# A change to a kernel

A Trainium2 kernel in Tile for eight cores. Each change is traced through the code before it is run; then its result is given, and at the end why.

## The inputs

From the reference program:

~~~python
D_MODEL = 1024
BATCH = 1
SEQ = 512
DEPTH = 2
N_MIXERS = 4
EPS = 1e-6
D_FF = 2816
REL_BUCKETS = 32
REL_MAX_DIST = 2048
REL_HEADS = 8
A_HEADS = 8
A_HEAD_DIM = D_MODEL // A_HEADS
IDX_HEADS = 8
IDX_DIM = 64
TOPK_MAX = 256
Q_BLOCK = 128
A_SPLITS = (D_MODEL, 2 * D_MODEL, 3 * D_MODEL,
            3 * D_MODEL + IDX_HEADS * IDX_DIM,
            3 * D_MODEL + IDX_HEADS * IDX_DIM + IDX_DIM)
A_IN = 3 * D_MODEL + IDX_HEADS * IDX_DIM + IDX_DIM + IDX_HEADS
B_CHUNK = 128
B_HALF = 3 * D_MODEL
B_GROUPS = 8
C_KERNEL = 31
D_PAIRS = ((128, 1), (512, 4), (2048, 16))
D_NGROUPS = len(D_PAIRS)
D_HEADS = 8
D_HEAD_DIM = 64
D_BLOCK = 128
D_SPAN = D_BLOCK * max(dil for _, dil in D_PAIRS)
D_IN = 3 * D_NGROUPS * D_HEADS * D_HEAD_DIM
D_OUT = D_HEADS * D_HEAD_DIM
kernel_name = "hybrid_interleaved_dsa_gmlp_conv_dilated"
_drawn_inputs = setup_float32
def setup_float32(seed: int = 0) -> dict:
    key = jax.random.key(0)
    ks = jax.random.split(key, 32)
    nrm = lambda k, shape, s: jax.random.normal(k, shape, jnp.float32) * s
    nA, nB, nC, nD = n_uses(0), n_uses(1), n_uses(2), n_uses(3)
    D = D_MODEL
    return {
        "x": nrm(ks[0], (BATCH, SEQ, D), 1.0),
        "norm_g": 1.0 + nrm(ks[1], (DEPTH, 3, D), 0.05),
        "final_g": 1.0 + nrm(ks[2], (D,), 0.05),
        "ffn_w_in": nrm(ks[3], (DEPTH, 2, D, 2 * D_FF), D ** -0.5),
        "ffn_w_out": nrm(ks[4], (DEPTH, 2, D_FF, D), D_FF ** -0.5),
        "rel_table": nrm(ks[5], (REL_BUCKETS, REL_HEADS), 0.5),
        "a_w_in": nrm(ks[6], (nA, D, A_IN), D ** -0.5),
        "a_w_out": nrm(ks[7], (nA, D, D), D ** -0.5),
        "b_w_in": nrm(ks[8], (nB, D, 2 * B_HALF), D ** -0.5),
        "b_b_in": nrm(ks[9], (nB, 2 * B_HALF), 0.02),
        "b_ln_g": 1.0 + nrm(ks[10], (nB, B_HALF), 0.05),
        "b_ln_b": nrm(ks[11], (nB, B_HALF), 0.02),
        "b_w_sp": nrm(ks[12], (nB, B_GROUPS, B_CHUNK, B_CHUNK), B_CHUNK ** -0.5),
        "b_b_sp": 1.0 + nrm(ks[13], (nB, B_GROUPS, B_CHUNK), 0.05),
        "b_w_out": nrm(ks[14], (nB, B_HALF, D), B_HALF ** -0.5),
        "c_w_pw1": nrm(ks[15], (nC, D, 2 * D), D ** -0.5),
        "c_b_pw1": nrm(ks[16], (nC, 2 * D), 0.02),
        "c_w_dw": nrm(ks[17], (nC, C_KERNEL, D), C_KERNEL ** -0.5),
        "c_b_dw": nrm(ks[18], (nC, D), 0.02),
        "c_ln_g": 1.0 + nrm(ks[19], (nC, D), 0.05),
        "c_ln_b": nrm(ks[20], (nC, D), 0.02),
        "c_w_pw2": nrm(ks[21], (nC, D, D), D ** -0.5),
        "c_b_pw2": nrm(ks[22], (nC, D), 0.02),
        "d_w_in": nrm(ks[23], (nD, D, D_IN), D ** -0.5),
        "d_w_out": nrm(ks[24], (nD, D_OUT, D), D_OUT ** -0.5),
    }
def setup_float32(seed=0):
    import zlib
    import numpy as np
    out = dict(_drawn_inputs(seed))
    spreads = {}
    factors = {'b_b_in': 3.843, 'b_ln_g': 3.371, 'b_ln_b': 8.0, 'b_b_sp': 3.186}
    for name, (base, spread) in spreads.items():
        noise = np.random.default_rng([zlib.crc32(name.encode()), seed]).standard_normal(out[name].shape)
        drawn = base * np.exp(spread * noise) if base else spread * noise
        out[name] = __import__('jax').numpy.asarray(drawn.astype(out[name].dtype))
    for name, factor in factors.items():
        out[name] = (out[name] * factor).astype(out[name].dtype)
    return out
def setup_inputs():
    return {k: jnp.asarray(v).astype(jnp.bfloat16) for k, v in setup_float32(0).items()}
~~~

## The kernel

This version passes the check below. Parts that the changes do not touch are left out, as marked.

~~~python
import math
import ml_dtypes
import numpy as np
import concourse.bass as bass
from concourse import mybir
AF = mybir.ActivationFunctionType
ALU = mybir.AluOpType
AX = mybir.AxisListType
BF = mybir.dt.bfloat16
F32 = mybir.dt.float32
C8 = ("core_a", "core_b", "hbm")
G = [list(range(8))]
D = 1024
S = 512
T = 128
NCH = S // T
FF = 352
EPS = 1e-6
NEG = -1e30
REPL = -3e38
def input_shard_spec():
    return {
# ... lines 23 to 32 left out
def _bucket(d):
    d = np.maximum(d, 0)
    df = np.maximum(d, 1).astype(np.float32)
    large = 16 + (np.log(df / np.float32(16)) / np.float32(math.log(2048 / 16)) * np.float32(16)).astype(np.int32)
    large = np.minimum(large, 31)
    return np.where(d < 16, d, large)
def _consts():
    bf = ml_dtypes.bfloat16
    ident = np.eye(128, dtype=np.float32)
# ... lines 42 to 62 left out
def kernel(tc, ins, outs):
# ... lines 64 to 66 left out
    c_main = nc.inline_tensor(cmain, name="c_main")
    c_cm = nc.inline_tensor(ccm, name="c_cm")
    scr = nc.dram_tensor("bias_scr", [1, 640], BF)
    pid = nc.sync.partition_id()
    PE, ACT, DVE, POOL = "PE", "ACT", "DVE", "POOL"
    COL = 0.066 / 128
    class Bk:
        def __init__(self, kind):
            self.kind, self.n, self.tile, self.end = kind, 0, None, 0.0
        def __getitem__(self, i):
            return self.tile[i]
    tasks = []
    class Tk:
        def __init__(self, eng, dur, fn, deps=(), pr=5, take=(), rel=(), lat=0.2, nb=0.0, tab=None):
            self.eng, self.dur, self.fn, self.pr, self.lat, self.nb, self.tab = eng, dur, fn, pr, lat, nb, tab
            self.deps = [d for d in deps if d is not None]
            self.take = [take] if isinstance(take, Bk) else list(take)
            self.rel = [rel] if isinstance(rel, Bk) else list(rel)
            for b in self.rel:
                b.n += 1
            self.kids = []
            self.left = len(self.deps)
            self.done = None
            for d in self.deps:
                d.kids.append(self)
            self.idx = len(tasks)
            tasks.append(self)
    from contextlib import ExitStack
    with ExitStack() as es:
# ... lines 96 to 98 left out
        for i in range(6):
            free["f"].append((0.0, pps.tile([128, 512], F32, name=f"bf{i}")))
        for i in range(2):
            free["b"].append((0.0, pps.tile([128, 8, 128], BF, name=f"bb{i}")))
        def sb(name, shape, dt=BF):
            return pool.tile(shape, dt, name=name)
        def per(name, shape, dt=BF):
            return [sb(f"{name}{c}", shape, dt) for c in range(NCH)]
        xin = sb("xin", [128, NCH, D])
        consts = sb("consts", [128, 1152])
        ident = consts[:, 0:128]
# ... lines 110 to 122 left out
        pend = []
        def pace(inst):
            for d in pend.pop(0)[1]():
                tc.add_manual_dep(d.ins, inst.ins.name, mybir.DependencyInfo(mybir.DependencyClass.Sync, mybir.DependencyReason.DATA), reason="load pacing")
        def ensure(tag):
            while any(t == tag for t, _ in pend):
                pend.pop(0)[1]()
        def load_ffn(l, j, later=True):
            w = sb(f"fwi{l}{j}", [128, 8, 2, FF])
            src = ins["ffn_w_in"]
            fw_in[l, j] = w
            wo = sb(f"fwo{l}{j}", [128, 3, D])
            fw_out[l, j] = wo
            srco = ins["ffn_w_out"]
            def piece_in(k):
                s = src[l, j, k * 128:(k + 1) * 128, :].rearrange("p (g f) -> p g f", g=2)
                return [nc.sync.dma_start(out=w[:, k, :, :], in_=s[:, :, bass.ds(pid * FF, FF)])]
            def piece_out(m):
                n = (128, 128, 96)[m]
                return [nc.sync.dma_start(out=wo[0:n, m, :], in_=srco[l, j, m * 128:m * 128 + n, :])]
            if later:
                pend.extend([((l, j), (lambda k=k: piece_in(k))) for k in range(8)] + [((l, j), (lambda m=m: piece_out(m))) for m in range(3)])
            else:
                return piece_in, piece_out
        pin, pout = load_ffn(0, 0, later=False)
        for k in range(8):
            pin(k)
        nc.sync.dma_start(out=xin[:, 1, :], in_=x[0, 128:256, :])
        for m in range(3):
            pout(m)
        for c in range(2, NCH):
            nc.sync.dma_start(out=xin[:, c, :], in_=x[0, c * 128:(c + 1) * 128, :])
        xown = sb("xown", [128, NCH, 128])
        nc.sync.dma_start(out=xown[:], in_=x[0, :, bass.ds(pid * 128, 128)].rearrange("(c p) d -> p c d", p=128))
        for i, (l, k) in enumerate(((0, 1), (0, 2), (1, 0), (1, 1), (1, 2))):
            nc.sync.dma_start(out=rows2[i:i + 1, :], in_=ng[l, k:k + 1, bass.ds(pid * 128, 128)])
        nc.sync.dma_start(out=rows2[5:6, :], in_=ins["final_g"][:].rearrange("(k p) -> k p", p=128))
        nc.sync.dma_start(out=rows2[6:9, :], in_=ins["b_b_in"][0, bass.ds(pid * 384, 384)].rearrange("(k p) -> k p", p=128))
        nc.sync.dma_start(out=rows2[9:12, :], in_=ins["b_ln_g"][0, :].rearrange("(k p) -> k p", p=128))
        nc.sync.dma_start(out=consts[:, 128:1152], in_=c_main[:, 128:1152])
        rel = sb("rel", [33, 1])
        nc.sync.dma_start(out=rel[0:32, :], in_=ins["rel_table"][:, :])
        aw = ins["a_w_in"]
        wix = sb("wix", [128, 8, 584])
        for q in range(4):
            nc.sync.dma_start(out=wix[:, 2 * q:2 * q + 2, :], in_=aw[0, q * 256:(q + 1) * 256, 3072:3656].rearrange("(k p) c -> p k c", p=128))
        cmt = sb("cmt", [128, 256], F32)
        nc.sync.dma_start(out=cmt[:], in_=c_cm[bass.ds(pid * 128, 128), :])
        wqkv = sb("wqkv", [128, 8, 3, 128])
        for i in range(3):
            nc.sync.dma_start(out=wqkv[:, :, i, :], in_=aw[0, :, bass.ds(pid * 128 + i * D, 128)].rearrange("(k p) c -> p k c", p=128))
        wki2 = sb("wki2", [128, 8, 2, 64])
        awo = sb("awo", [128, D])
        pend.append(("a", lambda: [nc.sync.dma_start(out=awo[:], in_=ins["a_w_out"][0, :, :])]))
        load_ffn(0, 1)
        load_ffn(1, 0)
        bw = sb("bw", [128, 8, 2, 384])
        bwo = sb("bwo", [128, 3, D])
        def piece_b(k):
            s = ins["b_w_in"][0, k * 128:(k + 1) * 128, :].rearrange("p (g f) -> p g f", g=2)
            return [nc.sync.dma_start(out=bw[:, k, :, :], in_=s[:, :, bass.ds(pid * 384, 384)])]
# ... lines 184 to 194 left out
        ones = sb("ones", [128, 128])
# ... lines 196 to 198 left out
        onesf = sb("onesf", [128, 256], F32)
        nc.gpsimd.memset(onesf[:], 1.0)
        nc.gpsimd.memset(rel[32:33, :], NEG)
        xm = sb("xm", [128, 8, 64])
        nc.gpsimd.memset(xm[:, :, 48:64], 0.0)
        cols = sb("cols", [128, 32], F32)
        gcol = cols
        xg = per("xg", [128, 8, 128])
        ss = per("ss", [8, 128])
        ssrow = per("ssrow", [1, 128])
        xb = per("xb", [128, 128])
        sq = per("sq", [128, 128])
        part = per("part", [128, 8, 128])
        yy = per("y", [128, 128])
        hh = per("h", [128, 128], F32)
        msc = per("msc", [128, 1], F32)
        rcol = per("rcol", [128, 1], F32)
        rbf = per("rbf", [128, 1])
        Rt = per("R", [128, 128], F32)
# ... lines 218 to 220 left out
        mine = per("mine", [128, 8, 16])
        streams = [f"c{c}" for c in range(NCH)]
        def copy_any(o, i):
            return lambda e: (nc.scalar.activation(o(), i(), AF.Copy) if e == ACT else nc.vector.tensor_copy(o(), i()))
        def mm_seq(out_fn, lst):
            def f():
                for (o, l, r, st, sp) in lst():
                    nc.tensor.matmul(o, l, r, start=st, stop=sp)
            return f
        def pow_task(dst, src, deps, pr=0):
            return Tk(POOL, 0.5, lambda: nc.gpsimd.tensor_tensor(dst, src, mhalf[:], ALU.pow), deps, pr=pr, lat=0.1)
        def stat(c, dep, need_R):
            b = Bk("f")
            t = Tk(PE, 0.03, lambda: nc.tensor.matmul(b[:, 0:1], ss[c][:], ones[0:8, 0:1], start=True, stop=True), [dep], pr=0, take=b)
            t = Tk(DVE, 0.07, lambda: nc.vector.tensor_scalar(msc[c][:], b[:, 0:1], 1.0 / D, EPS, ALU.mult, ALU.add), [t], pr=0, rel=b)
            r = pow_task(rcol[c][:], msc[c][:], [t])
            if not need_R:
                return r, None
            t = Tk(DVE, 0.07, lambda: nc.vector.tensor_copy(rbf[c][:], rcol[c][:]), [r], pr=0)
            b2 = Bk("f")
            t = Tk(PE, 0.066, lambda: nc.tensor.matmul(b2[:, 0:128], rbf[c][:].to_broadcast([128, 128]), ident, start=True, stop=True), [t], pr=0, take=b2)
            t = Tk(ACT, 0.16, lambda: nc.scalar.activation(Rt[c][:], b2[:, 0:128], AF.Copy), [t], pr=0, rel=b2)
            return r, t
        def proj(c, pr, lhs, rhs, kk, deps):
            ev = []
            for half in range(2):
                b = Bk("f")
                ts = []
                for q in range(2):
                    def f(half=half, q=q, b=b):
                        for n in (2 * q, 2 * q + 1):
                            for m, kp in enumerate(kk):
                                nc.tensor.matmul(b[:, n * 128:(n + 1) * 128], lhs(m, kp, half * 4 + n), rhs(m, kp), start=(m == 0), stop=(m == len(kk) - 1))
                    ts.append(Tk(PE, 256 * COL * len(kk), f, deps if q == 0 else [ts[0]], pr=pr - 0.5, take=b if q == 0 else (), lat=0.2 if q else 0.0))
                ev.append(Tk("ANY", 0.5, copy_any(lambda half=half: part[c][:, 4 * half:4 * half + 4, :], lambda b=b: b[:].rearrange("p (a f) -> p a f", a=4)), [ts[1]], pr=1, rel=b))
            def rs():
                with tc.collective(replica_groups=G, shared_outs=[yy[c][:]], shared_ins=[part[c][:]], sems=1, stream=streams[c]) as cc:
                    i = cc.remote_dma_broadcast_einops(yy[c][:], part[c][:], remote_sem=cc.sems[0], reduce="R p S f -> S p f", op=ALU.add)
                    cc.wait_inc(cc.sems[0], i, acquire=[yy[c][:]], acquire_for_writing=[part[c][:]])
            return Tk(POOL, 0.9, rs, ev, pr=1, lat=2.1)
        def pub(c, dep, scale, gi, with_mine=False, extra=()):
            t = Tk(DVE, 0.2, lambda: nc.vector.scalar_tensor_tensor(hh[c][:], yy[c][:], scale, hh[c][:], ALU.mult, ALU.add), [dep, *extra], pr=0, lat=0.15)
            t1 = Tk(ACT, 0.2, lambda: nc.scalar.activation(sq[c][:], hh[c][:], AF.Square), [t], pr=0)
            t2 = Tk(DVE, 0.2, lambda: nc.vector.tensor_scalar(xb[c][:], hh[c][:], gcol[:, gi:gi + 1], None, ALU.mult), [t], pr=0)
            b = Bk("f")
            t3 = Tk(PE, 0.066, lambda: nc.tensor.matmul(b[0:1, 0:128], ones[:, 0:1], sq[c][:], start=True, stop=True), [t1], pr=0, take=b)
            t4 = Tk(ACT, 0.16, lambda: nc.scalar.activation(ssrow[c][:], b[0:1, 0:128], AF.Copy), [t3], pr=0, rel=b)
            def ag():
                so = [xg[c][:], ss[c][:]]
                if with_mine:
                    so.append(mine[c][:])
                with tc.collective(replica_groups=G, shared_outs=so, sems=len(so), stream=streams[c]) as cc:
                    i = cc.remote_dma_broadcast_einops(xg[c][:], xb[c][:], remote_sem=cc.sems[0], repeat="R p f -> S p R f")
                    cc.wait_inc(cc.sems[0], i, acquire=[xg[c][:]])
                    i = cc.remote_dma_broadcast_einops(ss[c][:], ssrow[c][:], remote_sem=cc.sems[1], repeat="R p f -> S (R p) f")
                    cc.wait_inc(cc.sems[1], i, acquire=[ss[c][:]])
                    if with_mine:
                        i = cc.remote_dma_broadcast_einops(mine[c][:], xb[c][:], remote_sem=cc.sems[2], rearrange="R p (S t) -> S p R t")
                        cc.wait_inc(cc.sems[2], i, acquire=[mine[c][:]])
            return Tk(POOL, 0.6, ag, [t2, t4], pr=1, lat=1.4)
        WID = (128, 128, 96)
        def ffn(c, l, j, pr, xdeps, r, gi, xparts=None, **kw):
            w, wo = fw_in[l, j], fw_out[l, j]
            bg, bu = Bk("f"), Bk("f")
            def part_mm(b, gu, k0, k1):
                def f():
                    ensure((l, j))
                    for k in range(k0, k1):
                        nc.tensor.matmul(b[:, 0:FF], xg[c][:, k, :], w[:, k, gu, :], start=(k == 0), stop=(k == 7))
                return f
            last = None
            lt = [None, None]
            steps = [(gu, q) for gu in range(2) for q in range(2)] if xparts is None else [(gu, q) for q in range(2) for gu in range(2)]
            for (gu, q) in steps:
                dd = [last] + (list(xdeps) if last is None else []) + ([xparts[q]] if xparts is not None else [])
                last = Tk(PE, 4 * FF * COL, part_mm(bg if gu == 0 else bu, gu, 4 * q, 4 * q + 4), dd, pr=pr, take=[bg, bu] if last is None else (), lat=0.0)
                lt[gu] = last
            tg = Tk(ACT, 0.42, lambda: nc.scalar.activation(sl[c][:], bg[:, 0:FF], AF.Silu, scale=rcol[c][:]), [lt[0], r], pr=2, rel=bg, nb=0, tab="silu")
            th = Tk(DVE, 0.47, lambda: nc.vector.scalar_tensor_tensor(hid[c][:, 0:FF], bu[:, 0:FF], rcol[c][:], sl[c][:], ALU.mult, ALU.mult), [tg, lt[1], r], pr=2, rel=bu)
            bb = Bk("b")
            def tr():
                for m in range(3):
                    nc.tensor.transpose(bb[0:WID[m], m, :], hid[c][:, m * 128:m * 128 + WID[m]], ident)
            t = Tk(PE, 0.2, tr, [th], pr=1, take=bb)
            def cp(e):
                o2, i2 = hT[c][0:96, 2, :], bb[0:96, 2, :]
                o1, i1 = hT[c][:, 0:2, :], bb[:, 0:2, :]
                if e == ACT:
                    nc.scalar.activation(o1, i1, AF.Copy)
                    return nc.scalar.activation(o2, i2, AF.Copy)
                nc.vector.tensor_copy(o1, i1)
                return nc.vector.tensor_copy(o2, i2)
            t = Tk("ANY", 0.42, cp, [t], pr=1, rel=bb)
            t = proj(c, pr, lambda m, kp, nn: wo[0:kp, m, nn * 128:(nn + 1) * 128], lambda m, kp: hT[c][0:kp, m, :], WID, [t])
            return pub(c, t, 0.5, gi, **kw)
        b0 = Bk("b")
        def g0():
            nc.tensor.transpose(b0[:, 0, 0:8], rows[0:8, :], ident[0:8, 0:8])
        t = Tk(PE, 0.05, g0, [], pr=0, take=b0, nb=2.5)
        tg0 = Tk(DVE, 0.08, lambda: nc.vector.tensor_copy(gcol[:, 0:8], b0[:, 0, 0:8]), [t], pr=0, rel=b0)
        rem = {}
        def block0(c):
            nb = (2.4, 8.4, 11.5, 12.3)[c]
            b = Bk("b")
            def tr(h):
                def f():
                    for k in range(4 * h, 4 * h + 4):
                        nc.tensor.transpose(b[:, k, :], xin[:, c, k * 128:(k + 1) * 128], ident)
                return f
            xp = []
            prev = None
            for h in range(2):
                prev = Tk(PE, 0.3, tr(h), [prev], pr=2, take=b if h == 0 else (), nb=nb)
                xp.append(Tk(DVE, 0.6, lambda h=h: nc.vector.tensor_tensor(xg[c][:, 4 * h:4 * h + 4, :], b[:, 4 * h:4 * h + 4, :], gcol[:, 4 * h:4 * h + 4].unsqueeze(2).to_broadcast([128, 4, 128]), ALU.mult), [prev, tg0], pr=2, rel=b))
            t = Tk(ACT, 1.0, lambda: nc.scalar.activation(part[c][:].rearrange("p a b -> p (a b)"), xin[:, c, :], AF.Square, accum_out=msc[c][:]), [], pr=2, nb=nb)
            t = Tk(DVE, 0.07, lambda: nc.vector.tensor_scalar(msc[c][:], msc[c][:], 1.0 / D, EPS, ALU.mult, ALU.add), [t], pr=1)
            return xp, pow_task(rcol[c][:], msc[c][:], [t])
        b_h = Bk("b")
        def hi_tr():
            for c in range(NCH):
                nc.tensor.transpose(b_h[:, c, :], xown[:, c, :], ident)
            nc.tensor.transpose(b_h[:, 4, 0:12], rows2[0:12, :], ident[0:12, 0:12])
# ... lines 343 to 353 left out
        vv = sb("vv", [128, NCH, 128])
        qT = per("qT", [128, 128])
        QS = 128 ** -0.5
        hank = sb("hank", [128, 512])
        gv = sb("gv", [1, 640])
        bh1, bh2 = Bk("f"), Bk("f")
        def bias_mm():
            nc.tensor.matmul(bh1[0:1, 0:512], rel[:], onehot[:, 0:512], start=True, stop=True)
            nc.tensor.matmul(bh2[0:1, 0:128], rel[:], onehot[:, 512:640], start=True, stop=True)
        t = Tk(PE, 0.35, bias_mm, [], pr=6, take=[bh1, bh2], nb=19.0)
        t1 = Tk(DVE, 0.6, lambda: nc.vector.tensor_copy(gv[:, 0:512], bh1[0:1, 0:512]), [t], pr=6, rel=bh1)
        def bias_fin():
            nc.vector.tensor_copy(gv[:, 512:640], bh2[0:1, 0:128])
            nc.sync.dma_start(out=scr[:, :], in_=gv[:])
            nc.sync.dma_start(out=hank[:], in_=bass.AP(scr, 0, [[1, 128], [1, 512]]))
        t_hank = Tk(DVE, 0.2, bias_fin, [t1], pr=6, rel=bh2, lat=5.0)
        def wki():
            for i in range(2):
                nc.gpsimd.tensor_copy(wki2[:, :, i, :], wix[:, :, 512:576])
        t_wki = Tk(POOL, 1.0, wki, [], pr=6, nb=21.0)
        st_a = [stat(c, ag0[c], True) for c in range(NCH)]
        t_ki, t_q, t_k, t_v = [], [], [], []
        for c in range(NCH):
            r, R = st_a[c]
            b = Bk("f")
            def kimm(c=c, b=b):
                for k in range(8):
                    nc.tensor.matmul(b[:, 0:128], wki2[:, k, :, :].rearrange("p a b -> p (a b)"), xg[c][:, k, :], start=(k == 0), stop=(k == 7))
            t = Tk(PE, 1024 * COL, kimm, [ag0[c], t_wki], pr=1, take=b)
            t_ki.append(Tk(DVE, 0.25, lambda c=c, b=b: nc.vector.tensor_tensor(kiT[:, c * 128:(c + 1) * 128], b[:, 0:128], Rt[c][:], ALU.mult), [t, R], pr=0.5, rel=b))
        for c in range(NCH):
            r, R = st_a[c]
            b = Bk("f")
            def qmm(i, c=c, b=b):
                def f():
                    for k in range(8):
                        if i < 2:
                            nc.tensor.matmul(b[:, i * 128:(i + 1) * 128], wqkv[:, k, i, :], xg[c][:, k, :], start=(k == 0), stop=(k == 7))
                        else:
                            nc.tensor.matmul(b[:, i * 128:(i + 1) * 128], xg[c][:, k, :], wqkv[:, k, 2, :], start=(k == 0), stop=(k == 7))
                return f
            pr = 11 + c * 0.1
            p0 = Tk(PE, 1024 * COL, qmm(0), [ag0[c]], pr=pr, take=b)
            p1 = Tk(PE, 1024 * COL, qmm(1), [p0], pr=pr)
            p2 = Tk(PE, 1024 * COL, qmm(2), [p1], pr=pr)
            t_q.append(Tk(DVE, 0.25, lambda c=c, b=b: nc.vector.scalar_tensor_tensor(qT[c][:], b[:, 0:128], QS, Rt[c][:], ALU.mult, ALU.mult), [p0, R], pr=3, rel=b))
            t_k.append(Tk(DVE, 0.25, lambda c=c, b=b: nc.vector.tensor_tensor(kT[:, c * 128:(c + 1) * 128], b[:, 128:256], Rt[c][:], ALU.mult), [p1, R], pr=3, rel=b))
            t_v.append(Tk(ACT, 0.2, lambda c=c, b=b: nc.scalar.activation(vv[:, c, :], b[:, 256:384], AF.Copy, scale=rcol[c][:]), [p2, r], pr=3, rel=b))
        TP = 0
# ... lines 403 to 409 left out
        L = sb("L", [128, 128], F32)
# ... lines 411 to 416 left out
        rlu = [sb(f"rlu{i}", [128, 512], F32) for i in range(2)]
        bq, bwi = Bk("f"), Bk("f")
        def qimm(t0):
            def f():
                for t in (t0, t0 + 1):
                    for k in range(8):
                        nc.tensor.matmul(bq[:, t * 64:(t + 1) * 64], wix[:, k, t * 128:(t + 1) * 128], xm[:, k, :], start=(k == 0), stop=(k == 7))
            return f
        t = Tk(PE, 1024 * COL, qimm(0), t_xm, pr=TP, take=bq, lat=0)
        t = Tk(PE, 1024 * COL, qimm(2), [t], pr=TP)
        t_qi = Tk(DVE, 0.35, lambda: nc.vector.tensor_copy(qi[:], bq[:, 0:256].rearrange("p (a b) -> p a b", a=4)), [t], pr=TP, rel=bq)
        def wimm():
            for ln in range(2):
                for k in range(8):
                    nc.tensor.matmul(bwi[ln * 64:(ln + 1) * 64, 0:8], xm[:, k, :], wix[:, k, 576:584], start=(k == 0), stop=(k == 7))
        t = Tk(PE, 0.3, wimm, t_xm, pr=TP, take=bwi)
        t_wi = Tk(DVE, 0.08, lambda: nc.vector.tensor_copy(wi[:], bwi[:, 0:8]), [t], pr=TP, rel=bwi)
        heads = (0, 2, 4, 6, 1, 3, 5, 7)
        prev = None
        for hb in range(4):
            b = Bk("f")
            def smm(hb=hb, b=b):
                for u in range(2):
                    hd = heads[hb * 2 + u]
                    o = 64 * (hd % 2)
                    for ln in range(2):
                        nc.tensor.matmul(b[ln * 64:(ln + 1) * 64, u * 256:(u + 1) * 256], qi[o:o + 64, hd // 2, :], kiT[o:o + 64, ln * 256:(ln + 1) * 256], start=True, stop=True)
# ... lines 444 to 454 left out
        def m1():
            nc.vector.tensor_copy(Lb[:], L[64:128, ::-1])
            nc.vector.tensor_tensor(Lb[:], Lb[:], L[0:64, :], ALU.max)
            nc.vector.tensor_reduce(th_[0:64, :], Lb[:], AX.X, ALU.min)
            return nc.vector.tensor_copy(th_[64:128, :], th_[0:64, :])
        def m2():
            nc.vector.tensor_scalar(gt[:], sc[:], th_[:], 0.0, ALU.is_gt, ALU.add, accum_out=cnt[:, 0:1])
            nc.vector.tensor_scalar(eq[:], sc[:], th_[:], 0.0, ALU.is_equal, ALU.add, accum_out=cnt[:, 1:2])
            nc.vector.tensor_copy(c1[:], cnt[64:128, 0:1])
            nc.vector.tensor_tensor_scan(wrk[:], onesf[:], eq[:], 0.0, ALU.mult, ALU.add)
            nc.vector.tensor_tensor(c1[:], c1[:], cnt[0:64, 0:1], ALU.add)
            nc.vector.tensor_scalar(al[0:64, :], c1[:], -1.0, 128.0, ALU.mult, ALU.add)
            nc.vector.tensor_tensor(al[64:128, :], al[0:64, :], cnt[0:64, 1:2], ALU.subtract)
            nc.vector.scalar_tensor_tensor(eq[:], wrk[:], al[:], eq[:], ALU.is_le, ALU.mult)
            return nc.vector.scalar_tensor_tensor(mk[:], gt[:], -1.0, eq[:], ALU.add, ALU.add)
        prev = Tk(DVE, 1.0, m1, [prev], pr=TP, lat=0.13)
        t_mk = Tk(DVE, 3.2, m2, [prev], pr=TP)
        masks = [None] + [sb(f"mask{c}", [128, (c + 1) * 128]) for c in range(1, NCH)]
        t_mask = [None]
        for c in range(1, NCH):
            def mag(c=c):
                mt = masks[c]
                nn = (c + 1) * 128
                with tc.collective(replica_groups=G, shared_outs=[mt[:]], sems=2, stream=streams[c]) as cc:
                    for ln in range(2):
# ... lines 480 to 482 left out
                        r0 = ln * 64 + (c - 1) * 16
                        inc = cc.remote_dma_broadcast_einops(mt[:, ln * 256:ln * 256 + w], mk[r0:r0 + 16, 0:w], remote_sem=cc.sems[ln], repeat="R p f -> S (R p) f")
                        cc.wait_inc(cc.sems[ln], inc, acquire=[mt[:, ln * 256:ln * 256 + w]])
            t_mask.append(Tk(POOL, 0.8, mag, [t_mk], pr=0.5, lat=1.0))
        def attn(c):
            n = (c + 1) * 128
            pr = 12 + c * 0.01
            p, pT, oT = sb(f"p{c}", [128, n]), sb(f"pT{c}", [128, c + 1, 128]), sb(f"oT{c}", [128, 128])
            nm, l_, rl = (sb(f"{q}{c}", [128, 1], F32) for q in ("nm", "l", "rl"))
            b = Bk("f")
            def lg():
                nc.tensor.matmul(b[:, 0:n], qT[c][:], kT[:, 0:n], start=True, stop=False)
                nc.tensor.matmul(b[:, 0:n], anti, hank[:, 512 - n:512], start=False, stop=(c == 0))
                if c > 0:
                    nc.tensor.matmul(b[:, 0:n], bigid, masks[c][:], start=False, stop=True)
            t = Tk(PE, 3 * n * COL, lg, [t_q[c], *t_k[:c + 1], t_hank, t_mask[c]], pr=1.2, take=b)
            t = Tk(DVE, 0.1 + n * 0.001, lambda: nc.vector.tensor_reduce(nm[:], b[:, 0:n], AX.X, ALU.max, negate=True), [t], pr=1)
            t = Tk(ACT, 0.1 + n * 0.001, lambda: nc.scalar.activation(p[:], b[:, 0:n], AF.Exp, bias=nm[:], accum_out=l_[:]), [t], pr=1, rel=b, tab="exp")
            def nrm():
                nc.vector.reciprocal(rl[:], l_[:])
                return nc.vector.tensor_scalar(p[:], p[:], rl[:], None, ALU.mult)
            t = Tk(DVE, 0.25 + n * 0.0005, nrm, [t], pr=1)
            bb = Bk("b")
            def tr():
                for q in range(c + 1):
                    nc.tensor.transpose(bb[:, q, :], p[:, q * 128:(q + 1) * 128], ident)
            t = Tk(PE, 0.066 * (c + 1), tr, [t], pr=1, take=bb)
            t = Tk("ANY", 0.1 + n * 0.0008, copy_any(lambda: pT[:], lambda: bb[:, 0:c + 1, :]), [t], pr=1, rel=bb)
            b2 = Bk("f")
            def pv():
                for q in range(c + 1):
                    nc.tensor.matmul(b2[:, 0:128], vv[:, q, :], pT[:, q, :], start=(q == 0), stop=(q == c))
            t = Tk(PE, 0.066 * (c + 1), pv, [t, *t_v[:c + 1]], pr=1, take=b2)
            t = Tk("ANY", 0.2, copy_any(lambda: oT[:], lambda: b2[:, 0:128]), [t], pr=1, rel=b2)
            def lhs(m, kp, nn):
                ensure("a")
                return awo[:, nn * 128:(nn + 1) * 128]
            t = proj(c, pr, lhs, lambda m, kp: oT[:], (128,), [t])
            return pub(c, t, 1.0, 9)
# ... lines 522 to 524 left out
        def wtr():
            ensure("b")
            nc.tensor.transpose(bt[:, 0, :], wsp[:], ident)
# ... lines 528 to 530 left out
        def cbmm():
            for m in range(3):
                nc.tensor.matmul(bcb[:, m * 128:(m + 1) * 128], blnb[:, m * 128:(m + 1) * 128], wspT[:], start=True, stop=False)
                nc.tensor.matmul(bcb[:, m * 128:(m + 1) * 128], ones[0:1, :], bspr[:], start=False, stop=True)
# ... lines 535 to 543 left out
        def mixb(c, pr, ag):
            r, R = stat(c, ag, True)
            b = Bk("f")
            def vmm(k0):
                def f():
                    ensure("b")
                    for k in range(k0, k0 + 4):
                        nc.tensor.matmul(b[:, 0:384], xg[c][:, k, :], bw[:, k, 1, :], start=(k == 0), stop=(k == 7))
                return f
            t = Tk(PE, 4 * 384 * COL, vmm(0), [ag], pr=pr, take=b, lat=0)
            tv = t = Tk(PE, 4 * 384 * COL, vmm(4), [t], pr=pr)
            t = Tk(DVE, 0.5, lambda: nc.vector.scalar_tensor_tensor(vt[c % 2][:], b[:, 0:384], rcol[c][:], bvin[:], ALU.mult, ALU.add), [t, r], pr=1, rel=b)
            t = Tk(ACT, 0.45, lambda: nc.scalar.activation(vgl[c][:], vt[c % 2][:], AF.Gelu_apprx_tanh), [t], pr=1, tab="gelu")
            t = Tk(DVE, 0.47, lambda: nc.vector.bn_stats(st6[c][:], vgl[c][:]), [t], pr=1)
            def ag6():
                with tc.collective(replica_groups=G, shared_outs=[sts[c][:]], sems=1, stream=streams[c]) as cc:
                    i = cc.remote_dma_broadcast_einops(sts[c][:], st6[c][:], remote_sem=cc.sems[0], repeat="R p f -> S p R f")
                    cc.wait_inc(cc.sems[0], i, acquire=[sts[c][:]])
            t_sts = Tk(POOL, 0.8, ag6, [t], pr=1, lat=0.8)
            b2 = Bk("f")
            def umm(m):
                def f():
                    for k in range(8):
                        nc.tensor.matmul(b2[:, m * 128:(m + 1) * 128], bw[:, k, 0, m * 128:(m + 1) * 128], xg[c][:, k, :], start=(k == 0), stop=(k == 7))
                return f
            t = tv
            for m in range(3):
                t = Tk(PE, 1024 * COL, umm(m), [t], pr=pr, take=b2 if m == 0 else (), lat=0 if m < 2 else 0.2)
            ut, yb, vh = hT[c], hT[c], hid[c]
            t = Tk(DVE, 0.5, lambda: nc.vector.tensor_tensor(uf[c % 2][:], b2[:, 0:384].rearrange("p (a f) -> p a f", a=3), Rt[c][:].unsqueeze(1).to_broadcast([128, 3, 128]), ALU.mult), [t, R], pr=2, rel=b2)
# ... lines 574 to 579 left out
            def spm():
                for m in range(3):
                    nc.tensor.matmul(b3[:, m * 128:(m + 1) * 128], vh[:, m * 128:(m + 1) * 128], wspT[:], start=True, stop=True)
# ... lines 583 to 589 left out
        def final(c, ag):
            r, _ = stat(c, ag, False)
            bb = Bk("b")
            def tr():
                for k in range(8):
                    nc.tensor.transpose(bb[:, k, :], xg[c][:, k, :], ident)
            t = Tk(PE, 0.53, tr, [ag], pr=1, take=bb)
            ot = part[c][:].rearrange("p a b -> p (a b)")
            t1 = Tk(DVE, 0.4, lambda: nc.vector.tensor_scalar(ot[:, 0:512], bb[:, 0:4, :].rearrange("p a b -> p (a b)"), rcol[c][:], None, ALU.mult), [t, r], pr=1, rel=bb)
            def fin():
                i = nc.scalar.activation(ot[:, 512:1024], bb[:, 4:8, :].rearrange("p a b -> p (a b)"), AF.Copy, scale=rcol[c][:])
                nc.sync.dma_start(out=out[0, c * 128:(c + 1) * 128, :], in_=ot)
                return i
            Tk(ACT, 0.55, fin, [t, r, t1], pr=1, rel=bb)
        for c in range(NCH):
            ag = attn(c)
            for st, (l, j, gi) in enumerate(((0, 1, 10), (1, 0, 11), None, (1, 1, 13)) if False else ((0, 1, 10), (1, 0, 11), (0, 0, 0), (1, 1, 13))):
# ... lines 607 to 609 left out
                else:
                    r, _ = stat(c, ag, False)
                    ag = ffn(c, l, j, pr, [ag], r, gi)
            final(c, ag)
        def run():
            engs = {PE: 0.0, ACT: 0.0, DVE: 0.0, POOL: 0.0}
            tab = [None]
            ready = [t for t in tasks if t.left == 0]
            next_piece = [17.0]
            last_inst = [None]
            n = 0
            def est(t, e):
                s = max(t.rt, engs[e])
                if t.take:
                    need = {}
                    for b in t.take:
                        need[b.kind] = need.get(b.kind, 0) + 1
                    for k, q in need.items():
                        if len(free[k]) < q:
                            return None
                        s = max(s, sorted(z for z, _ in free[k])[q - 1])
                return s
            for t in ready:
                t.rt = t.nb
            while ready:
# ... lines 635 to 651 left out
                for b in t.take:
                    lst = sorted(free[b.kind], key=lambda q: q[0])
                    z, b.tile = lst[0]
                    free[b.kind] = lst[1:]
                if pend and s >= next_piece[0] and last_inst[0] is not None:
                    pace(last_inst[0])
                    next_piece[0] = s + 1.1
                inst = t.fn(e) if t.eng == "ANY" else t.fn()
                if inst is not None and e in (ACT, DVE):
                    last_inst[0] = inst
                if t.tab and e == ACT:
                    tab[0] = t.tab
                engs[e] = end
                t.done = end
                for b in t.rel:
                    b.n -= 1
                    b.end = max(b.end, end)
                    if b.n == 0:
                        free[b.kind].append((b.end + 0.2, b.tile))
                ready.remove(t)
                n += 1
# ... lines 673 to 682 left out
~~~

## The check

Each version is built for the chip and then run in the instruction-level simulator with its race detector on. The run must end, and the outputs must be finite and agree with the reference within bounds. A version can fail by a data race, a semaphore race, a deadlock, NaN or inf, wrong values, a read of memory that it has not written, or a refusal by the build. The simulator fills memory that was never written with NaN and refuses most reads of bytes that still belong to an earlier tile. Tile gives a tile its slot at its first write; tiles of one tag take their slots in the order in which the code first writes them, while other ready work may be reordered; a deadlock over slots is found when the kernel is built.

## Change 1, to the kernel above

~~~diff
--- before.py
+++ after.py
@@ -77,7 +77,8 @@
             return self.tile[i]
     tasks = []
     class Tk:
-        def __init__(self, eng, dur, fn, deps=(), pr=5, take=(), rel=(), lat=0.2, nb=0.0, tab=None):
+        def __init__(self, eng, dur, fn, deps=(), pr=5, take=(), rel=(), lat=0.2, nb=0.0, tab=None, pre=0.0, xfer=0.0):
+            self.pre, self.xfer = pre, xfer
             self.eng, self.dur, self.fn, self.pr, self.lat, self.nb, self.tab = eng, dur, fn, pr, lat, nb, tab
             self.deps = [d for d in deps if d is not None]
             self.take = [take] if isinstance(take, Bk) else list(take)
@@ -145,9 +146,9 @@
             else:
                 return piece_in, piece_out
         pin, pout = load_ffn(0, 0, later=False)
+        nc.sync.dma_start(out=xin[:, 1, :], in_=x[0, 128:256, :])
         for k in range(8):
             pin(k)
-        nc.sync.dma_start(out=xin[:, 1, :], in_=x[0, 128:256, :])
         for m in range(3):
             pout(m)
         for c in range(2, NCH):
@@ -159,20 +160,22 @@
         nc.sync.dma_start(out=rows2[5:6, :], in_=ins["final_g"][:].rearrange("(k p) -> k p", p=128))
         nc.sync.dma_start(out=rows2[6:9, :], in_=ins["b_b_in"][0, bass.ds(pid * 384, 384)].rearrange("(k p) -> k p", p=128))
         nc.sync.dma_start(out=rows2[9:12, :], in_=ins["b_ln_g"][0, :].rearrange("(k p) -> k p", p=128))
-        nc.sync.dma_start(out=consts[:, 128:1152], in_=c_main[:, 128:1152])
         rel = sb("rel", [33, 1])
-        nc.sync.dma_start(out=rel[0:32, :], in_=ins["rel_table"][:, :])
         aw = ins["a_w_in"]
         wix = sb("wix", [128, 8, 584])
+        wki2 = sb("wki2", [128, 8, 2, 64])
+        nc.sync.dma_start(out=wki2[:, :, 0, :], in_=aw[0, :, 3584:3648].rearrange("(k p) c -> p k c", p=128))
+        cmt = sb("cmt", [128, 256], F32)
+        wqkv = sb("wqkv", [128, 8, 3, 128])
+        awo = sb("awo", [128, D])
+        for i in range(3):
+            for q in range(2):
+                pend.append(("qkv", lambda i=i, q=q: [nc.sync.dma_start(out=wqkv[:, 4 * q:4 * q + 4, i, :], in_=aw[0, q * 512:(q + 1) * 512, bass.ds(pid * 128 + i * D, 128)].rearrange("(k p) c -> p k c", p=128))]))
+        pend.append(("bias", lambda: [nc.sync.dma_start(out=consts[:, 128:1152], in_=c_main[:, 128:1152]),
+                                      nc.sync.dma_start(out=rel[0:32, :], in_=ins["rel_table"][:, :])]))
         for q in range(4):
-            nc.sync.dma_start(out=wix[:, 2 * q:2 * q + 2, :], in_=aw[0, q * 256:(q + 1) * 256, 3072:3656].rearrange("(k p) c -> p k c", p=128))
-        cmt = sb("cmt", [128, 256], F32)
-        nc.sync.dma_start(out=cmt[:], in_=c_cm[bass.ds(pid * 128, 128), :])
-        wqkv = sb("wqkv", [128, 8, 3, 128])
-        for i in range(3):
-            nc.sync.dma_start(out=wqkv[:, :, i, :], in_=aw[0, :, bass.ds(pid * 128 + i * D, 128)].rearrange("(k p) c -> p k c", p=128))
-        wki2 = sb("wki2", [128, 8, 2, 64])
-        awo = sb("awo", [128, D])
+            pend.append(("ix", lambda q=q: [nc.sync.dma_start(out=wix[:, 2 * q:2 * q + 2, :], in_=aw[0, q * 256:(q + 1) * 256, 3072:3656].rearrange("(k p) c -> p k c", p=128))]))
+        pend.append(("ix", lambda: [nc.sync.dma_start(out=cmt[:], in_=c_cm[bass.ds(pid * 128, 128), :])]))
         pend.append(("a", lambda: [nc.sync.dma_start(out=awo[:], in_=ins["a_w_out"][0, :, :])]))
         load_ffn(0, 1)
         load_ffn(1, 0)
@@ -203,10 +206,10 @@
         nc.gpsimd.memset(xm[:, :, 48:64], 0.0)
         cols = sb("cols", [128, 32], F32)
         gcol = cols
-        xg = per("xg", [128, 8, 128])
-        ss = per("ss", [8, 128])
-        ssrow = per("ssrow", [1, 128])
-        xb = per("xb", [128, 128])
+        XW = 130
+        xg = per("xg", [128, 8, XW])
+        xb = per("xb", [128, XW])
+        junk8 = per("junk8", [128, 8], F32)
         sq = per("sq", [128, 128])
         part = per("part", [128, 8, 128])
         yy = per("y", [128, 128])
@@ -230,9 +233,10 @@
         def pow_task(dst, src, deps, pr=0):
             return Tk(POOL, 0.5, lambda: nc.gpsimd.tensor_tensor(dst, src, mhalf[:], ALU.pow), deps, pr=pr, lat=0.1)
         def stat(c, dep, need_R):
-            b = Bk("f")
-            t = Tk(PE, 0.03, lambda: nc.tensor.matmul(b[:, 0:1], ss[c][:], ones[0:8, 0:1], start=True, stop=True), [dep], pr=0, take=b)
-            t = Tk(DVE, 0.07, lambda: nc.vector.tensor_scalar(msc[c][:], b[:, 0:1], 1.0 / D, EPS, ALU.mult, ALU.add), [t], pr=0, rel=b)
+            def ms():
+                v = xg[c][:].rearrange("p a b -> p (a b)").bitcast(F32).rearrange("p (a b) -> p a b", b=XW // 2)[:, :, XW // 2 - 1]
+                return nc.vector.tensor_scalar(junk8[c][:], v, 1.0 / D, EPS / 8, ALU.mult, ALU.add, accum_out=msc[c][:])
+            t = Tk(DVE, 0.07, ms, [dep], pr=0)
             r = pow_task(rcol[c][:], msc[c][:], [t])
             if not need_R:
                 return r, None
@@ -257,27 +261,25 @@
                 with tc.collective(replica_groups=G, shared_outs=[yy[c][:]], shared_ins=[part[c][:]], sems=1, stream=streams[c]) as cc:
                     i = cc.remote_dma_broadcast_einops(yy[c][:], part[c][:], remote_sem=cc.sems[0], reduce="R p S f -> S p f", op=ALU.add)
                     cc.wait_inc(cc.sems[0], i, acquire=[yy[c][:]], acquire_for_writing=[part[c][:]])
-            return Tk(POOL, 0.9, rs, ev, pr=1, lat=2.1)
+            return Tk(POOL, 0.75, rs, ev, pr=1, lat=0.4, xfer=1.46)
         def pub(c, dep, scale, gi, with_mine=False, extra=()):
             t = Tk(DVE, 0.2, lambda: nc.vector.scalar_tensor_tensor(hh[c][:], yy[c][:], scale, hh[c][:], ALU.mult, ALU.add), [dep, *extra], pr=0, lat=0.15)
             t1 = Tk(ACT, 0.2, lambda: nc.scalar.activation(sq[c][:], hh[c][:], AF.Square), [t], pr=0)
-            t2 = Tk(DVE, 0.2, lambda: nc.vector.tensor_scalar(xb[c][:], hh[c][:], gcol[:, gi:gi + 1], None, ALU.mult), [t], pr=0)
+            t2 = Tk(DVE, 0.2, lambda: nc.vector.tensor_scalar(xb[c][:, 0:128], hh[c][:], gcol[:, gi:gi + 1], None, ALU.mult), [t], pr=0)
             b = Bk("f")
-            t3 = Tk(PE, 0.066, lambda: nc.tensor.matmul(b[0:1, 0:128], ones[:, 0:1], sq[c][:], start=True, stop=True), [t1], pr=0, take=b)
-            t4 = Tk(ACT, 0.16, lambda: nc.scalar.activation(ssrow[c][:], b[0:1, 0:128], AF.Copy), [t3], pr=0, rel=b)
+            t3 = Tk(PE, 0.03, lambda: nc.tensor.matmul(b[:, 0:1], sq[c][:], ones[:, 0:1], start=True, stop=True), [t1], pr=0, take=b)
+            t4 = Tk("ANY", 0.08, copy_any(lambda: xb[c][:, 128:130].bitcast(F32), lambda: b[:, 0:1]), [t3], pr=0, rel=b)
             def ag():
-                so = [xg[c][:], ss[c][:]]
+                so = [xg[c][:]]
                 if with_mine:
                     so.append(mine[c][:])
                 with tc.collective(replica_groups=G, shared_outs=so, sems=len(so), stream=streams[c]) as cc:
                     i = cc.remote_dma_broadcast_einops(xg[c][:], xb[c][:], remote_sem=cc.sems[0], repeat="R p f -> S p R f")
                     cc.wait_inc(cc.sems[0], i, acquire=[xg[c][:]])
-                    i = cc.remote_dma_broadcast_einops(ss[c][:], ssrow[c][:], remote_sem=cc.sems[1], repeat="R p f -> S (R p) f")
-                    cc.wait_inc(cc.sems[1], i, acquire=[ss[c][:]])
                     if with_mine:
-                        i = cc.remote_dma_broadcast_einops(mine[c][:], xb[c][:], remote_sem=cc.sems[2], rearrange="R p (S t) -> S p R t")
-                        cc.wait_inc(cc.sems[2], i, acquire=[mine[c][:]])
-            return Tk(POOL, 0.6, ag, [t2, t4], pr=1, lat=1.4)
+                        i = cc.remote_dma_broadcast_einops(mine[c][:], xb[c][:, 0:128], remote_sem=cc.sems[1], rearrange="R p (S t) -> S p R t")
+                        cc.wait_inc(cc.sems[1], i, acquire=[mine[c][:]])
+            return Tk(POOL, 0.1, ag, [t2, t4], pr=1, lat=0.4, pre=0.75, xfer=0.75)
         WID = (128, 128, 96)
         def ffn(c, l, j, pr, xdeps, r, gi, xparts=None, **kw):
             w, wo = fw_in[l, j], fw_out[l, j]
@@ -286,7 +288,7 @@
                 def f():
                     ensure((l, j))
                     for k in range(k0, k1):
-                        nc.tensor.matmul(b[:, 0:FF], xg[c][:, k, :], w[:, k, gu, :], start=(k == 0), stop=(k == 7))
+                        nc.tensor.matmul(b[:, 0:FF], xg[c][:, k, 0:128], w[:, k, gu, :], start=(k == 0), stop=(k == 7))
                 return f
             last = None
             lt = [None, None]
@@ -313,6 +315,11 @@
             t = Tk("ANY", 0.42, cp, [t], pr=1, rel=bb)
             t = proj(c, pr, lambda m, kp, nn: wo[0:kp, m, nn * 128:(nn + 1) * 128], lambda m, kp: hT[c][0:kp, m, :], WID, [t])
             return pub(c, t, 0.5, gi, **kw)
+        wb = Bk("f")
+        def warm():
+            for _ in range(24):
+                nc.tensor.matmul(wb[:, 0:128], ones[:], ones[:], start=True, stop=True)
+        Tk(PE, 2.2, warm, [], pr=9, take=wb, rel=wb)
         b0 = Bk("b")
         def g0():
             nc.tensor.transpose(b0[:, 0, 0:8], rows[0:8, :], ident[0:8, 0:8])
@@ -320,7 +327,7 @@
         tg0 = Tk(DVE, 0.08, lambda: nc.vector.tensor_copy(gcol[:, 0:8], b0[:, 0, 0:8]), [t], pr=0, rel=b0)
         rem = {}
         def block0(c):
-            nb = (2.4, 8.4, 11.5, 12.3)[c]
+            nb = (2.4, 3.2, 10.5, 11.3)[c]
             b = Bk("b")
             def tr(h):
                 def f():
@@ -331,7 +338,7 @@
             prev = None
             for h in range(2):
                 prev = Tk(PE, 0.3, tr(h), [prev], pr=2, take=b if h == 0 else (), nb=nb)
-                xp.append(Tk(DVE, 0.6, lambda h=h: nc.vector.tensor_tensor(xg[c][:, 4 * h:4 * h + 4, :], b[:, 4 * h:4 * h + 4, :], gcol[:, 4 * h:4 * h + 4].unsqueeze(2).to_broadcast([128, 4, 128]), ALU.mult), [prev, tg0], pr=2, rel=b))
+                xp.append(Tk(DVE, 0.6, lambda h=h: nc.vector.tensor_tensor(xg[c][:, 4 * h:4 * h + 4, 0:128], b[:, 4 * h:4 * h + 4, :], gcol[:, 4 * h:4 * h + 4].unsqueeze(2).to_broadcast([128, 4, 128]), ALU.mult), [prev, tg0], pr=2, rel=b))
             t = Tk(ACT, 1.0, lambda: nc.scalar.activation(part[c][:].rearrange("p a b -> p (a b)"), xin[:, c, :], AF.Square, accum_out=msc[c][:]), [], pr=2, nb=nb)
             t = Tk(DVE, 0.07, lambda: nc.vector.tensor_scalar(msc[c][:], msc[c][:], 1.0 / D, EPS, ALU.mult, ALU.add), [t], pr=1)
             return xp, pow_task(rcol[c][:], msc[c][:], [t])
@@ -358,9 +365,10 @@
         gv = sb("gv", [1, 640])
         bh1, bh2 = Bk("f"), Bk("f")
         def bias_mm():
+            ensure("bias")
             nc.tensor.matmul(bh1[0:1, 0:512], rel[:], onehot[:, 0:512], start=True, stop=True)
             nc.tensor.matmul(bh2[0:1, 0:128], rel[:], onehot[:, 512:640], start=True, stop=True)
-        t = Tk(PE, 0.35, bias_mm, [], pr=6, take=[bh1, bh2], nb=19.0)
+        t = Tk(PE, 0.35, bias_mm, [], pr=6, take=[bh1, bh2], nb=26.0)
         t1 = Tk(DVE, 0.6, lambda: nc.vector.tensor_copy(gv[:, 0:512], bh1[0:1, 0:512]), [t], pr=6, rel=bh1)
         def bias_fin():
             nc.vector.tensor_copy(gv[:, 512:640], bh2[0:1, 0:128])
@@ -368,9 +376,8 @@
             nc.sync.dma_start(out=hank[:], in_=bass.AP(scr, 0, [[1, 128], [1, 512]]))
         t_hank = Tk(DVE, 0.2, bias_fin, [t1], pr=6, rel=bh2, lat=5.0)
         def wki():
-            for i in range(2):
-                nc.gpsimd.tensor_copy(wki2[:, :, i, :], wix[:, :, 512:576])
-        t_wki = Tk(POOL, 1.0, wki, [], pr=6, nb=21.0)
+            nc.gpsimd.tensor_copy(wki2[:, :, 1, :], wki2[:, :, 0, :])
+        t_wki = Tk(POOL, 0.55, wki, [], pr=6, nb=14.0)
         st_a = [stat(c, ag0[c], True) for c in range(NCH)]
         t_ki, t_q, t_k, t_v = [], [], [], []
         for c in range(NCH):
@@ -378,7 +385,7 @@
             b = Bk("f")
             def kimm(c=c, b=b):
                 for k in range(8):
-                    nc.tensor.matmul(b[:, 0:128], wki2[:, k, :, :].rearrange("p a b -> p (a b)"), xg[c][:, k, :], start=(k == 0), stop=(k == 7))
+                    nc.tensor.matmul(b[:, 0:128], wki2[:, k, :, :].rearrange("p a b -> p (a b)"), xg[c][:, k, 0:128], start=(k == 0), stop=(k == 7))
             t = Tk(PE, 1024 * COL, kimm, [ag0[c], t_wki], pr=1, take=b)
             t_ki.append(Tk(DVE, 0.25, lambda c=c, b=b: nc.vector.tensor_tensor(kiT[:, c * 128:(c + 1) * 128], b[:, 0:128], Rt[c][:], ALU.mult), [t, R], pr=0.5, rel=b))
         for c in range(NCH):
@@ -386,11 +393,12 @@
             b = Bk("f")
             def qmm(i, c=c, b=b):
                 def f():
+                    ensure("qkv")
                     for k in range(8):
                         if i < 2:
-                            nc.tensor.matmul(b[:, i * 128:(i + 1) * 128], wqkv[:, k, i, :], xg[c][:, k, :], start=(k == 0), stop=(k == 7))
+                            nc.tensor.matmul(b[:, i * 128:(i + 1) * 128], wqkv[:, k, i, :], xg[c][:, k, 0:128], start=(k == 0), stop=(k == 7))
                         else:
-                            nc.tensor.matmul(b[:, i * 128:(i + 1) * 128], xg[c][:, k, :], wqkv[:, k, 2, :], start=(k == 0), stop=(k == 7))
+                            nc.tensor.matmul(b[:, i * 128:(i + 1) * 128], xg[c][:, k, 0:128], wqkv[:, k, 2, :], start=(k == 0), stop=(k == 7))
                 return f
             pr = 11 + c * 0.1
             p0 = Tk(PE, 1024 * COL, qmm(0), [ag0[c]], pr=pr, take=b)
@@ -418,6 +426,7 @@
         bq, bwi = Bk("f"), Bk("f")
         def qimm(t0):
             def f():
+                ensure("ix")
                 for t in (t0, t0 + 1):
                     for k in range(8):
                         nc.tensor.matmul(bq[:, t * 64:(t + 1) * 64], wix[:, k, t * 128:(t + 1) * 128], xm[:, k, :], start=(k == 0), stop=(k == 7))
@@ -426,6 +435,7 @@
         t = Tk(PE, 1024 * COL, qimm(2), [t], pr=TP)
         t_qi = Tk(DVE, 0.35, lambda: nc.vector.tensor_copy(qi[:], bq[:, 0:256].rearrange("p (a b) -> p a b", a=4)), [t], pr=TP, rel=bq)
         def wimm():
+            ensure("ix")
             for ln in range(2):
                 for k in range(8):
                     nc.tensor.matmul(bwi[ln * 64:(ln + 1) * 64, 0:8], xm[:, k, :], wix[:, k, 576:584], start=(k == 0), stop=(k == 7))
@@ -483,7 +493,7 @@
                         r0 = ln * 64 + (c - 1) * 16
                         inc = cc.remote_dma_broadcast_einops(mt[:, ln * 256:ln * 256 + w], mk[r0:r0 + 16, 0:w], remote_sem=cc.sems[ln], repeat="R p f -> S (R p) f")
                         cc.wait_inc(cc.sems[ln], inc, acquire=[mt[:, ln * 256:ln * 256 + w]])
-            t_mask.append(Tk(POOL, 0.8, mag, [t_mk], pr=0.5, lat=1.0))
+            t_mask.append(Tk(POOL, 0.75, mag, [t_mk], pr=0.5, lat=0.4, xfer=0.3))
         def attn(c):
             n = (c + 1) * 128
             pr = 12 + c * 0.01
@@ -548,7 +558,7 @@
                 def f():
                     ensure("b")
                     for k in range(k0, k0 + 4):
-                        nc.tensor.matmul(b[:, 0:384], xg[c][:, k, :], bw[:, k, 1, :], start=(k == 0), stop=(k == 7))
+                        nc.tensor.matmul(b[:, 0:384], xg[c][:, k, 0:128], bw[:, k, 1, :], start=(k == 0), stop=(k == 7))
                 return f
             t = Tk(PE, 4 * 384 * COL, vmm(0), [ag], pr=pr, take=b, lat=0)
             tv = t = Tk(PE, 4 * 384 * COL, vmm(4), [t], pr=pr)
@@ -559,12 +569,12 @@
                 with tc.collective(replica_groups=G, shared_outs=[sts[c][:]], sems=1, stream=streams[c]) as cc:
                     i = cc.remote_dma_broadcast_einops(sts[c][:], st6[c][:], remote_sem=cc.sems[0], repeat="R p f -> S p R f")
                     cc.wait_inc(cc.sems[0], i, acquire=[sts[c][:]])
-            t_sts = Tk(POOL, 0.8, ag6, [t], pr=1, lat=0.8)
+            t_sts = Tk(POOL, 0.75, ag6, [t], pr=1, lat=0.4, xfer=0.07)
             b2 = Bk("f")
             def umm(m):
                 def f():
                     for k in range(8):
-                        nc.tensor.matmul(b2[:, m * 128:(m + 1) * 128], bw[:, k, 0, m * 128:(m + 1) * 128], xg[c][:, k, :], start=(k == 0), stop=(k == 7))
+                        nc.tensor.matmul(b2[:, m * 128:(m + 1) * 128], bw[:, k, 0, m * 128:(m + 1) * 128], xg[c][:, k, 0:128], start=(k == 0), stop=(k == 7))
                 return f
             t = tv
             for m in range(3):
@@ -592,7 +602,7 @@
             bb = Bk("b")
             def tr():
                 for k in range(8):
-                    nc.tensor.transpose(bb[:, k, :], xg[c][:, k, :], ident)
+                    nc.tensor.transpose(bb[:, k, :], xg[c][:, k, 0:128], ident)
             t = Tk(PE, 0.53, tr, [ag], pr=1, take=bb)
             ot = part[c][:].rearrange("p a b -> p (a b)")
             t1 = Tk(DVE, 0.4, lambda: nc.vector.tensor_scalar(ot[:, 0:512], bb[:, 0:4, :].rearrange("p a b -> p (a b)"), rcol[c][:], None, ALU.mult), [t, r], pr=1, rel=bb)
@@ -614,12 +624,13 @@
         def run():
             engs = {PE: 0.0, ACT: 0.0, DVE: 0.0, POOL: 0.0}
             tab = [None]
+            dma_free = [0.0]
             ready = [t for t in tasks if t.left == 0]
-            next_piece = [17.0]
+            next_piece = [10.0]
             last_inst = [None]
             n = 0
             def est(t, e):
-                s = max(t.rt, engs[e])
+                s = max(t.rt, engs[e] + t.pre)
                 if t.take:
                     need = {}
                     for b in t.take:
@@ -656,6 +667,7 @@
                 if pend and s >= next_piece[0] and last_inst[0] is not None:
                     pace(last_inst[0])
                     next_piece[0] = s + 1.1
+                    dma_free[0] = max(dma_free[0], s + 1.5) + 0.55
                 inst = t.fn(e) if t.eng == "ANY" else t.fn()
                 if inst is not None and e in (ACT, DVE):
                     last_inst[0] = inst
@@ -663,6 +675,8 @@
                     tab[0] = t.tab
                 engs[e] = end
                 t.done = end
+                if t.xfer:
+                    dma_free[0] = t.done = max(dma_free[0], end + 0.4) + t.xfer
                 for b in t.rel:
                     b.n -= 1
                     b.end = max(b.end, end)
~~~

### Trace

1. The hunks in order.
- `Tk` gains `pre` and `xfer`.
- The `xin[:, 1, :]` load moves ahead of the `pin` loop.
- The `wki2` half 0 gets its own DMA; the loads of `wqkv`, `consts[:,128:1152]`, `rel`, `wix` and `cmt` become `pend` entries.
- `xg` becomes [128,8,130] and `xb` [128,130]; `ss` and `ssrow` go; `junk8` arrives.
- `stat` becomes one DVE instruction; the `pub` statistic is a column per token, and its collective drops one semaphore.
- xg readers take `0:128`.
- A 24-matmul `warm` task takes one "f" bank.
- `ensure` calls are added for "bias", "qkv" and "ix"; `wki` copies half 0 to half 1.
- `run` models DMA occupancy and starts pacing at 10.0.

2. `wki2`. Old source: `wix[:, :, 512:576]`, where wix starts at column 3072, so columns 3584 to 3647. New source: `aw[0, :, 3584:3648]`, the same 64 columns, rearranged `(k p) c -> p k c` into half 0. `wki` copies half 0 to half 1 on Pool, within the same partitions, so no Q7 core reads what another wrote. `kimm` depends on `t_wki`, so both halves are emitted as written before its first read. Equal values, tracked order: closed.

3. Can a deferred load be emitted after its reader? The queue begins with 6 qkv pieces, 1 bias entry (two DMAs), 4 wix pieces, 1 cmt piece, then "a".
- `ensure(tag)` pops from the front while any entry has the tag. The first `qmm` call therefore empties pieces 0 to 5, whichever chunk runs first. Piece i=0,q=0 covers rows 0 to 511, k 0 to 3; i=2,q=1 covers rows 512 to 1023, k 4 to 7. All 24 (k,i) blocks are written.
- `bias_mm` calls `ensure("bias")` before reading `rel` and `onehot`. Row 32 of `rel` comes from the earlier memset and rows 0 to 31 from the DMA.
- `qimm` and `wimm` call `ensure("ix")`, which also drains everything in front, the bias entry included, and the cmt entry, which bears the same tag.

4. Which other reads of those bytes are printed? `anti` and `bigid` are used in `lg`, which depends on `t_hank`, and that follows `bias_mm`. `wix` is read only in `qimm` and `wimm` now that `wki` no longer uses it. The read of `cmt` is in no printed line; presumably it sits in the score lines 444 to 454, after `smm`, which needs `qi` and hence `qimm`. Some definitions in 110 to 122 are left out, so a reader of another constant column cannot be excluded. No printed reader is early.

5. Does pacing handle the new entries? `pace` loops over the list from `pop(0)[1]()`; bias returns two DMAs and each other entry one, so each gets its edge. The edge points at `last_inst[0]`, an ACT or DVE instruction already emitted, so a load waits on something ahead of it. `ms` returns its instruction and `copy_any` returns one too. No backward edge appears.

6. Layout of the statistic. `xg` has features on partitions and tokens along the free axis, as has `sq`. `matmul(b[:, 0:1], sq[c][:], ones[:, 0:1])` is sq.T @ ones: contraction over 128 features, output [128 tokens, 1]. It is copied as fp32 into `xb[c][:, 128:130].bitcast(F32)`: two bf16 elements, one fp32, byte 256 of a 260-byte row. The broadcast `R p f -> S p R f` places row R at byte 260R, so the fp32 sits at 256 + 260R: 256, 516, up to 2076. All are multiples of 4, satisfying the element-alignment rule which the Trainium skill's page "SBUF — State Buffer" states.

7. The reader: 8·130 = 1040 bf16 become 520 fp32, split with b=65, index 64. Fp32 index 64 + 65R is byte 256 + 260R, matching the writer for R = 0, 3 and 7. Shape [128,8], output `junk8` [128,8]. Is EPS right? If op1 acts per element and the sum follows, 8·EPS/8 = EPS; if the second scalar counts only once, the epsilon is 1.25e-7 beside a mean square far larger. Both fit the bounds. `msc` holds tokens on partitions, as `rcol` and the later `rbf` transpose need.

8. Columns 128:130 before the first broadcast. `block0` writes only `0:128`; its `ffn` reads `xg[c][:, k, 0:128]`, and its statistic comes from `accum_out` over `xin`. Every later `stat` hangs on a collective result that fills all 130 columns. Printed xg readers in `kimm`, `qmm`, `vmm`, `umm`, `final` are sliced too. Both halves of `xb` are written before `ag`, by its deps `[t2, t4]`. Thus no unwritten byte is read on a printed path.

9. Could the fp32 bits read as bf16 be NaN? The low half can carry an all-ones exponent pattern. It travels by a plain broadcast with no reduction and is used only through the fp32 view; no matmul or ALU takes it as bf16. Whether the simulator objects to such bits inside a copied bf16 payload is not on these lines. It remains the chief residue.

10. Semaphores. Without mine: one output, `sems=1`, index 0. With mine: `so` has 2 entries, `sems=2`, indices 0 and 1. Each wait uses the increment of its own broadcast. The removed ss broadcast took its wait, its acquire and its shared output along. `mine` gets `xb[c][:, 0:128]`, 8·16 columns, still [128,8,16]. The new DVE reader of xg touches a declared shared output, so the next broadcast must respect it as it does the matmuls.

11. `warm`: `wb.n` is 1; the take binds a bank and the release returns it in the same trip. The next holder's first matmul has `start=True`, and PE writes land in issue order per the Trainium skill's PSUM page. `ones` is [128,128]; its fill lies in 196 to 198, left out. N=128 fp32 fits a bank. The statistic copy runs on ACT or DVE from PSUM to fp32 SBUF, legal for both.

12. `run`: `pre`, `xfer` and `dma_free` alter estimated times, and through them which ready task is emitted next. A task still becomes ready only when `left` is 0, in an order fixed at build and the same for all cores. `stat` no longer needs a bank; `t3` still takes one and `t4` frees it. A bank cycle does not arise from this.

13. Weighing: the riskiest new access is the fp32 column packed in `xb`/`xg`; it closes on `[t2, t4]` and the matching offsets of steps 6 and 7. Deferred loads close on `ensure`. What remains is the bf16 payload carrying fp32 bits and the unseen readers. A pass is the forecast.

Verdict before the run: it passes the check (chance of passing: 71 in 100).

### Result

The version produced NaN or inf.

~~~text
concourse.bass_interp.WorkerFailure: Worker process crashed during simulation: 2 (exit code 1), 8 (exit code 1)
Worker 2 raised bass_rust.NonfiniteError: xb0_176 has 1 nan elements, 0.006009615384615385%
(The other workers' errors are in this exception's `raised`, and on stderr.)
~~~

## Trying a fix

Step 9 left this open: `xb0` is a [128, 130] bf16 tile, and 1/16640 is the reported 0.006009615384615385%. That one nan is likely the fp32 sum's low half in column 128. The cure stores the sum as finite bf16 values, as `ssrow` did.

~~~diff
--- before.py
+++ after.py
@@ -235,6 +235,5 @@
         def stat(c, dep, need_R):
             def ms():
-                v = xg[c][:].rearrange("p a b -> p (a b)").bitcast(F32).rearrange("p (a b) -> p a b", b=XW // 2)[:, :, XW // 2 - 1]
-                return nc.vector.tensor_scalar(junk8[c][:], v, 1.0 / D, EPS / 8, ALU.mult, ALU.add, accum_out=msc[c][:])
+                return nc.vector.tensor_scalar(junk8[c][:], xg[c][:, :, 128], 1.0 / D, EPS / 8, ALU.mult, ALU.add, accum_out=msc[c][:])
             t = Tk(DVE, 0.07, ms, [dep], pr=0)
             r = pow_task(rcol[c][:], msc[c][:], [t])
@@ -268,6 +267,6 @@
             t2 = Tk(DVE, 0.2, lambda: nc.vector.tensor_scalar(xb[c][:, 0:128], hh[c][:], gcol[:, gi:gi + 1], None, ALU.mult), [t], pr=0)
             b = Bk("f")
-            t3 = Tk(PE, 0.03, lambda: nc.tensor.matmul(b[:, 0:1], sq[c][:], ones[:, 0:1], start=True, stop=True), [t1], pr=0, take=b)
-            t4 = Tk("ANY", 0.08, copy_any(lambda: xb[c][:, 128:130].bitcast(F32), lambda: b[:, 0:1]), [t3], pr=0, rel=b)
+            t3 = Tk(PE, 0.03, lambda: nc.tensor.matmul(b[:, 0:2], sq[c][:], ones[:, 0:2], start=True, stop=True), [t1], pr=0, take=b)
+            t4 = Tk("ANY", 0.08, copy_any(lambda: xb[c][:, 128:130], lambda: b[:, 0:2]), [t3], pr=0, rel=b)
             def ag():
                 so = [xg[c][:]]
~~~

The matmul gives the same sum in two PSUM columns, and the copy rounds both to finite bf16, so all 130 columns of `xb` are written and none holds raw halves. `stat` reads column 128 of each of the eight rows. The rounding is that of the old `ss`, which passed. Space and semaphore counts stay as they were. The risks left are a fault hidden behind the first NaN, in the deferred loads or a left-out reader. Chance of passing: 79 in 100.

The patched version passed the check.

The run confirms that the NaN goes once the column pair holds converted bf16 values, and that this rounding stays within bounds; the patched version was not run on a chip. The patch cures the fault: it removes the raw halves and leaves the check alone. It gives up the fp32 width of the statistic, but keeps the single broadcast. The second copy, in column 129, is never read as a value.

## Why change 1 failed

In this simulator, raw fp32 bits in a bf16 tile are refused where they are counted as bf16 elements and one of them is not finite. The message counts over all 16640 elements of `xb0`, which is the shape and type in which the broadcast takes `xb[c][:]`. Whether the count is made at that read or over the tile as a whole is not shown, and a broadcast through an fp32 view was not tried. Before the change, `ssrow` and `ss` carried the sum as converted bf16, so no raw half existed. If the broadcast is a plain byte copy on a chip (not run), the fp32 bits would arrive unchanged, and on the printed lines only the checker objects.

The trace in hindsight. Step 9 put the right question, "Could the fp32 bits read as bf16 be NaN?", and saw the danger in the low half. It then set the checker's response aside as "not on these lines", and step 13 forecast a pass. The assumption was that only an instruction that computes on the bits as bf16 matters. Step 9's words "used only through the fp32 view" are false of the broadcast itself, which takes all 130 columns of `xb[c][:]` as bf16. The declaration `xb = per("xb", [128, XW])`, bf16 by default, beside the fp32 store was reason to doubt it.

The odds were not weighed. A random half is NaN with chance 254/65536, about 1 in 258. Each `pub` writes 128 such halves on each core, 1024 over eight cores, so about four are expected in one publication if the low bits are spread evenly. The failure was near certain once such tiles are tested.

Step 7's doubt about epsilon stayed open as two readings; the message does not touch it, and the patched version keeps `EPS / 8`. The offsets in steps 6 and 7 recount correctly. Step 12's "`stat` no longer needs a bank" is too broad: with `need_R` set, `stat` still takes the bank `b2`; the failure does not turn on it.

To carry over. When a change packs raw fp32 bits into a bf16 tile through `bitcast`, work out whether the low half can be a bf16 NaN or inf, how many such halves are written, and which accesses, transfers included, take them as bf16, since here the simulator counted NaN over bf16 elements although every printed instruction that computes on the pair uses the fp32 view.
